# A change to a kernel

A Trainium2 kernel in raw Bass. Each change is traced through the code before it is run; then its result is given, and at the end why.

## The inputs

From the reference program:

~~~python
D_MODEL = 1024
BATCH = 1
SEQ = 256
DEPTH = 1
CHUNK = 64
N_ATTN_HEADS = 8
HEAD_DIM = 64
D_ATTN = N_ATTN_HEADS * HEAD_DIM
D_LRU = D_MODEL - D_ATTN
N_LRU_BLOCKS = 8
LRU_BLOCK = D_LRU // N_LRU_BLOCKS
CONV_WIDTH = 4
LRU_C = 8.0
N_IDX_HEADS = 8
IDX_DIM = 64
TOPK_MAX = 256
Q_BLOCK = 128
NUM_BUCKETS = 32
MAX_DISTANCE = 128
D_FF = 2816
N_MOD = 9
EPS = 1e-6
SPLIT_SIZES = (D_ATTN, D_ATTN, D_ATTN, N_IDX_HEADS * IDX_DIM, IDX_DIM, N_IDX_HEADS, D_LRU, D_LRU)
D_IN = sum(SPLIT_SIZES)
DEPTH_2 = 2
HGRN_WIDTH = D_MODEL // 4
HGRN_HEADS = HGRN_WIDTH // HEAD_DIM
HGRN_KEY_DIM = HEAD_DIM
HGRN_VAL_DIM = HEAD_DIM
HGRN_KEY_WIDTH = HGRN_HEADS * HGRN_KEY_DIM
HGRN_CHUNK = 64
ATTN_WIDTH = 3 * D_MODEL // 8
ATTN_HEADS = ATTN_WIDTH // HEAD_DIM
DILATED_PAIRS = ((128, 1), (512, 4), (2048, 16))
ATTN_BLOCK = 128
MAX_DISTANCE_2 = 2048
SSM_WIDTH = D_MODEL - HGRN_WIDTH - ATTN_WIDTH
SSM_HEADS = SSM_WIDTH // HEAD_DIM
SSM_GROUPS = 2
SSM_STATE = 128
SSM_CONV = 4
def setup_inputs(seed=0):
    out = dict(first_inputs(seed))
    for name, value in second_inputs(seed + 1).items():
        if name != "x":
            out[name + "_2"] = value
    return out
def setup_inputs(seed=0):
    import zlib
    import numpy as np
    out = dict(_drawn_inputs(seed))
    spreads = {}
    factors = {'lru_conv_b': 3.131,
     'lru_b_a': 8.0,
     'lru_b_i': 8.0,
     'hgrn_norm_w_2': 8.0,
     'q_norm_w_2': 8.0,
     'k_norm_w_2': 8.0,
     'rel_bias_2': 5.023,
     'ssm_conv_b_2': 3.081,
     'ssm_d_2': 8.0,
     'ssm_norm_w_2': 3.837,
     'ffn_norm_w_2': 8.0,
     'peer_w_query_2': 3.271,
     'peer_sub_keys_2': 3.271,
     'peer_down_2': 3.576,
     'peer_up_2': 3.219}
    for name, (base, spread) in spreads.items():
        noise = np.random.default_rng([zlib.crc32(name.encode()), seed]).standard_normal(out[name].shape)
        drawn = base * np.exp(spread * noise) if base else spread * noise
        out[name] = jnp.asarray(drawn.astype(out[name].dtype))
    for name, factor in factors.items():
        out[name] = (out[name] * factor).astype(out[name].dtype)
    return out
~~~

## The kernel

This version passes the check below. Parts that the changes do not touch are left out, as marked.

~~~python
from contextlib import ExitStack
import numpy as np
import concourse.bass as bass
from concourse import mybir
F32 = mybir.dt.float32
U32 = mybir.dt.uint32
BF16 = mybir.dt.bfloat16
F32R = mybir.dt.float32r
ALU = mybir.AluOpType
ACT = mybir.ActivationFunctionType
AX = mybir.AxisListType
P = 128
S = 256
TB = S // P
D = 1024
KC = D // P
# ... lines 17 to 19 left out
BANK = 512
# ... lines 21 to 23 left out
N_MOD = 9
HEADS = 8
# ... lines 26 to 28 left out
ADA_SLOTS = 4
ADA_TILES = 4
ABSENT, TAKEN = -3.0e38, -3.3e38
LAYERS = 2
A2 = 6
# ... lines 34 to 36 left out
K16 = 16
# ... lines 38 to 58 left out
FIRST, HOME = {}, []
for _name, _stored, _order in STREAM:
    FIRST[_name] = len(HOME)
# ... lines 62 to 69 left out
def columns(spec):
    at, out = 0, {}
    for name, n in spec:
        out[name] = at
        at += n
    return out, at
SMALL1 = [("b_ada", 72), ("pre_g", 24), ("post_g", 24), ("conv_w", 16), ("conv_b", 4), ("b_a", 4),
          ("b_i", 4), ("lam", 4), ("attn_g", 4), ("lru_g", 4), ("w_idx", 64), ("w_a", 256), ("w_i", 256), ("rel", 8), ("rel2", 6)]
SMALL2 = [("attn_norm", 8), ("ffn_norm", 8), ("mix_g", 8), ("qn", 1), ("kn", 1), ("conv_w", 28), ("conv_b", 7),
# ... lines 79 to 85 stand in the diff
def program(nc, wts, ada, c_row, small1, small2, consts, consts1, x_in, lb_in, normrow, experts, out):
    ctx = ExitStack()
    with ctx:
        def sb(name, shape, dt=F32, stack=ctx):
            return stack.enter_context(nc.sbuf_tensor(name, shape, dt))
        def sem(name):
            return ctx.enter_context(nc.semaphore(name))
        cst = sb("cst", [P, WC])
        x = sb("x", [P, TB, D])
        ring = sb("ring", [P, SLOTS, TILE])
        bias_d0 = sb("bias_d0", [P, A2, P])
        bias_d1 = sb("bias_d1", [P, A2, S])
# ... lines 98 to 101 left out
        PS = ctx.enter_context(nc.psum_tensor("PS", [P, 8, BANK], F32))
        strip_t5 = nc.dram_tensor("strip_t5", (P, HEADS * BANK), F32, kind="Internal").ap()
        strips_one = nc.dram_tensor("strips_one", (HEADS + A2, BANK), F32, kind="Internal").ap()
        strip_dil = nc.dram_tensor("strip_dil", (P, A2 * BANK), F32, kind="Internal").ap()
        def C(name, n=None, rows=P):
            w = dict(CONST)[name]
# ... lines 108 to 114 stand in the diff
            attn_root attn_normed attn_T attn_by_scalar lam_in lam_exp lru_conv lru_gates lru_gates_sig lru_rate lru_decay
            lru_mult_in lru_mult lru_root lru_gelu lru_out lru_sq lru_sumsq lru_merged
            chain_v smalls2_loaded layer_small norm_row_loaded
            in_sq in_root xn_ready xn_T hT_in u_copied hg_T lev_ready lev_done merged cross_copied dt_in dt_exp halo xb_T
            xT_ready conv_done xbc_silu rates_ready qk_sq qk_sums qk_root qk_normed qk_T qk_ready o_done o_sq o_root ssm_in
            ssm_copied cum_in cum_exp cum_T decay_exp w_ready ssm_y y_gated y_sq y_root logits_ready max_ready probs_ready
# ... lines 121 to 123 left out
            out_stored""".split()
# ... lines 125 to 127 left out
        ada_loaded = [sem(f"ada_loaded{i}") for i in range(ADA_SLOTS)]
        one = ExitStack()
        row1 = sb("row1", [P, D], stack=one)
        xn = sb("xn", [P, TB, D], stack=one)
        lgt1 = xn.rearrange("p a n -> p (a n)").rearrange("p (h n) -> p h n", h=HEADS)
        hT = sb("hT", [P, KC, S], stack=one)
# ... lines 134 to 138 left out
        cst1 = sb("cst1", [P, WC1], stack=one)
# ... lines 140 to 143 left out
        modr = sb("modr", [P, 72], stack=one)
        modc = sb("modc", [P, 72], stack=one)
        prea = sb("prea", [P, 24], stack=one)
# ... lines 147 to 156 left out
        cact = sb("cact", [P, D], stack=one)
        bias_t1 = sb("bias_t1", [P, HEADS, S], stack=one)
        scr1 = sb("scr1", [P, 4096], stack=one)
        early = sb("early", [P, ADA_SLOTS * TILE], stack=one)
        ada_ring = early.rearrange("p (a n) -> p a n", a=ADA_SLOTS)
# ... lines 162 to 179 left out
        hot = sb("hot", [P, 32, K16], stack=two)[:, :, :]
# ... lines 181 to 212 left out
        def o1(name, a=0, n=1, rows=P):
            return s1[0:rows, C1[name] + a:C1[name] + a + n]
# ... lines 215 to 240 left out
        def mixer_scalar(act, i):
            l, tb = divmod(i, TB)
            n = P * (tb + 1)
            def chunk(c):
                act.wait_ge(m["tiles_used"], FIRST[f"in_{i}"] + 2 * c + 2)
                return PS[:, c % 2, :]
            yield 1
            if i >= TB:
                act.wait_ge(m["x_added"], i - TB + 1)
            else:
                act.wait_ge(m["x_ready"], 5 + i)
                act.wait_ge(m["smalls2_loaded"], 32)
            if tb == 0:
                act.dma_start(wrow[:, :], normrow[l:l + 1, :].to_broadcast([P, D])).then_inc(m["norm_row_loaded"], 16)
            act.activation(flat(lgt)[:, 0:D], x[:, tb, :], ACT.Square, accum_out=mst[:, 0:1]).then_inc(m["in_sq"], 1)
            act.wait_ge(m["in_sq"], i + 1)
            act.activation(mst[:, 1:2], mst[:, 0:1], ACT.Sqrt, bias=C("eps"), scale=1.0 / D).then_inc(m["in_root"], 1)
            yield 6
            for b in (0, 1):
                act.wait_ge(m["xn_T"], 2 * i + b + 1)
                for c in range(4 * b, 4 * b + 4):
                    last = act.activation(hTm[:, c, :], PS[:, G2 + b, (c % 4) * P:(c % 4 + 1) * P], ACT.Copy,
                                          scale=o2(l, "attn_norm", c))
# ... lines 264 to 273 left out
            act.copy(u[:, 768:1280], a).then_inc(m["u_copied"], 1)
# ... lines 275 to 277 left out
            act.copy(u[:, 1280:1664], a[:, 0:384]).then_inc(m["u_copied"], 1)
            if tb:
                act.copy(xT[:, :, 0:3], xT[:, :, P:P + 3]).then_inc(m["halo"], 1)
# ... lines 281 to 283 left out
            act.activation(dts[:, 18:24], dts[:, 12:18], ACT.Exp, scale=-1.0).then_inc(m["dt_exp"], 1)
# ... lines 285 to 289 left out
            act.copy(xT[:, 4:7, 3:P + 3], PS[:, G5, 0:384].rearrange("p (a n) -> p a n", a=3)).then_inc(m["xT_ready"], 1)
            yield 30
            a = chunk(3)
            act.copy(u[:, 1664:2176], a).then_inc(m["u_copied"], 1)
# ... lines 294 to 296 left out
            act.copy(i_tok[:, tb, :], a[:, 256:512]).then_inc(m["u_copied"], 1)
# ... lines 298 to 305 left out
            if tb:
                yield 43
                act.wait_ge(m["lev_done"], LEV[i] + 9)
                act.copy(Wx.rearrange("p (b n) -> p b n", b=2), PS[:, G2:G2 + 2, 0:256]).then_inc(m["cross_copied"], 1)
            yield 46
            act.wait_ge(m["qk_sums"], i + 1)
            act.activation(mst[:, 16:28], mst[:, 4:16], ACT.Sqrt, bias=C("eps"), scale=1.0 / DH).then_inc(m["qk_root"], 1)
# ... lines 313 to 315 left out
            act.copy(sc[:, 0:256 * (tb + 1)], PS[:, G5, 0:256 * (tb + 1)]).then_inc(m["ssm_copied"], 1)
# ... lines 317 to 323 left out
            act.activation(kT[:, :, tb * P:(tb + 1) * P], PS[:, G2 + 1, 0:384].rearrange("p (a n) -> p a n", a=3), ACT.Copy,
                           scale=o2(l, "kn")).then_inc(m["qk_ready"], 1)
            yield 55
            act.wait_ge(m["o_done"], i + 1)
            for h in range(4):
                act.activation(osq[:, h * DH:(h + 1) * DH], PS[:, 1, h * DH:(h + 1) * DH], ACT.Square,
                               accum_out=mst[:, 28 + h:29 + h]).then_inc(m["o_sq"], 1)
            act.wait_ge(m["o_sq"], 4 * i + 4)
            act.activation(mst[:, 32:36], mst[:, 28:32], ACT.Sqrt, bias=C("eps"), scale=1.0 / DH).then_inc(m["o_root"], 1)
# ... lines 333 to 336 left out
            for h in range(M2):
                last = act.activation(E[:, h, :], PS[:, G4 + h // 3, (h % 3) * P:(h % 3 + 1) * P], ACT.Exp,
                                      bias=dts[:, 60 + h:61 + h])
            last.then_inc(m["decay_exp"], 1)
            def probs(h0, h1, part):
                act.wait_ge(m["max_ready"], 2 * i + part)
                for h in range(h0, h1):
                    last = act.activation(lgt[:, h, 0:n], lgt[:, h, 0:n], ACT.Exp, bias=mst[:, 48 + h:49 + h],
                                          accum_out=mst[:, 54 + h:55 + h])
# ... lines 346 to 353 left out
            act.copy(v_tok[:, tb, :], a[:, 128:512]).then_inc(m["u_copied"], 1)
            yield 69
            act.wait_ge(m["y_gated"], i + 1)
            for g in range(2):
                act.activation(Wx[:, 192 * g:192 * g + 192], mx[:, 640 + 192 * g:832 + 192 * g], ACT.Square,
                               accum_out=mst[:, 36 + g:37 + g]).then_inc(m["y_sq"], 1)
            act.wait_ge(m["y_sq"], 2 * i + 2)
            act.activation(mst[:, 38:40], mst[:, 36:38], ACT.Sqrt, bias=C("eps"), scale=1.0 / 192).then_inc(m["y_root"], 1)
            yield 70
            act.wait_ge(m["pa_T"], 2 * i + 1)
            act.copy(prA[:, 0:4 * n], flat(PS[:, G2:G2 + 2, :])[:, 0:4 * n]).then_inc(m["pa_copied"], 1)
            yield 72
            act.wait_ge(m["pa_T"], 2 * i + 2)
            act.copy(prB[:, 0:2 * n], PS[:, G4, 0:2 * n]).then_inc(m["pa_copied"], 1)
            yield 80
            for b in (0, 1):
                act.wait_ge(m["mix_T"], 2 * i + b + 1)
                for c in range(4 * b, 4 * b + 4):
                    last = act.activation(hTm[:, c, :], PS[:, G2 + b, (c % 4) * P:(c % 4 + 1) * P], ACT.Copy,
                                          scale=o2(l, "mix_g", c))
# ... lines 374 to 376 left out
            act.activation(flat(lgt)[:, 0:D], x[:, tb, :], ACT.Square, accum_out=mst[:, 2:3]).then_inc(m["out_sq"], 1)
            act.wait_ge(m["out_sq"], i + 1)
            act.activation(mst[:, 3:4], mst[:, 2:3], ACT.Sqrt, bias=C("eps"), scale=1.0 / D).then_inc(m["out_root"], 1)
            yield 96
            for b in (0, 1):
                act.wait_ge(m["h_T"], 2 * i + b + 1)
                act.copy(hTm[:, 4 * b:4 * b + 4, :], PS[:, G4 + b, :].rearrange("p (a n) -> p a n", a=4)).then_inc(m["hT_query"], 1)
            for c in range(2):
                yield 101 + 10 * c
                act.wait_ge(m["tiles_used"], FIRST[f"query_{i}"] + 2 * c + 2)
                act.copy(u[:, c * BANK:(c + 1) * BANK], PS[:, c, :]).then_inc(m["q_copied"], 1)
                yield 105 + 10 * c
                act.wait_ge(m["q_T"], 2 * i + c + 1)
                act.copy(u[:, D + c * BANK:D + (c + 1) * BANK], PS[:, G2 + c, :]).then_inc(m["qT_copied"], 1)
# ... lines 391 to 396 left out
        def mixer_tensor(pe, i, tile):
            l, tb = divmod(i, TB)
            n = P * (tb + 1)
            def turn(bank, src, n):
                for c in range(n):
                    last = pe.transpose(PS[:, bank, c * P:(c + 1) * P], src[:, c * P:(c + 1) * P], ident)
                return last
            def weights(name, c, part, n=BANK):
# ... lines 405 to 408 left out
                if part % 2:
                    last.then_inc(m["tiles_used"], 1)
# ... lines 411 to 425 left out
            turn(G2, mx[:, 0:512], 4).then_inc(m["xn_T"], 1)
            turn(G2 + 1, mx[:, 512:1024], 4).then_inc(m["xn_T"], 1)
# ... lines 428 to 445 left out
            turn(G4, u[:, 0:512], 4).then_inc(m["hg_T"], 1)
# ... lines 447 to 472 left out
            turn(G5, u[:, 1280:1664], 3).then_inc(m["xb_T"], 1)
# ... lines 474 to 522 left out
            turn(G2 + 1, u[:, 2048:2432], 3).then_inc(m["qk_T"], 1)
# ... lines 524 to 602 left out
            turn(G2, mx[:, 0:512], 4).then_inc(m["mix_T"], 1)
            turn(G2 + 1, mx[:, 512:1024], 4).then_inc(m["mix_T"], 1)
# ... lines 605 to 613 left out
            turn(G4, htok[:, tb, 0:512], 4).then_inc(m["h_T"], 1)
            turn(G5, htok[:, tb, 512:1024], 4).then_inc(m["h_T"], 1)
# ... lines 616 to 627 left out
            def query_turn(c):
                pe.wait_ge(m["q_copied"], 2 * i + c + 1)
                turn(G2 + c, u[:, c * BANK:(c + 1) * BANK], 4).then_inc(m["q_T"], 1)
# ... lines 631 to 652 left out
        def mixer_vector(v, V, i):
            l, tb = divmod(i, TB)
            n = P * (tb + 1)
            if i == 0:
                V(v.tensor_tensor(lbt[:, 4:6], lbt[:, 2:4], lbt[:, 0:2], ALU.subtract))
                v.sem_inc(m["layer_small"], 1)
# ... lines 659 to 664 stand in the diff
                V(v.memset(xT[:, :, 0:3], 0.0))
            v.wait_ge(m["in_root"], i + 1)
            V(v.reciprocal(mst[:, 1:2], mst[:, 1:2]))
            v.tensor_scalar(mx[:, :], x[:, tb, :], mst[:, 1:2], None, ALU.mult).then_inc(m["xn_ready"], 1)
            q, f, key = HB[:, 0:256], HB[:, 256:512], HB[:, 512:768]
            yield 16
            v.wait_ge(m["hg_T"], i + 1)
            V(v.tensor_copy(HB[:, 0:512], PS[:, G4, :]))
            if l and tb == 0:
                v.wait_ge(m["layer_small"], 2)
                V(v.tensor_scalar(lbt[:, 4:6], lbt[:, 6:8], -1.0, 1.0, ALU.mult, ALU.add))
# ... lines 676 to 680 left out
            v.tensor_scalar(key, f, -1.0, 1.0, ALU.mult, ALU.add).then_inc(m["lev_ready"], 1)
# ... lines 682 to 751 left out
            v.sem_inc(m["conv_done"], 1)
# ... lines 753 to 773 left out
            v.tensor_tensor(flat(lgt)[:, 768:1536].rearrange("p (h n) -> p h n", h=M2), da.unsqueeze(2).to_broadcast([P, M2, P]),
                            C("tri").unsqueeze(1).to_broadcast([P, M2, P]), ALU.mult).then_inc(m["rates_ready"], 1)
# ... lines 776 to 788 left out
            v.sem_inc(m["cum_in"], 1)
# ... lines 790 to 792 left out
            bias = bias_d1 if tb else bias_d0
            def maxima(h0, h1, part):
                v.wait_ge(m["logits_ready"], 2 * i + part)
                for h in range(h0, h1):
                    V.go(v.tensor_tensor_reduce(out=lgt[:, h, 0:n], in0=PS[:, G2 + h % 2, (h - h0) // 2 * n:(h - h0) // 2 * n + n],
                                                in1=bias[:, h, 0:n], scale=1.0, scalar=-3.0e38, op0=ALU.add, op1=ALU.max,
                                                accum_out=mst[:, 42 + h:43 + h]))
# ... lines 800 to 831 left out
            two_ = y.rearrange("p (g d) -> p g d", g=2)
# ... lines 833 to 839 left out
            for h in range(2):
                yield 86 + 4 * h
                v.wait_ge(m["tiles_used"], FIRST[f"out_{i}"] + 2 * h + 2)
# ... lines 843 to 890 left out
        def picks_vector(v, V, i, beside=None, opening=None):
            iota = C("iota")
# ... lines 893 to 902 left out
            def search(g, step):
# ... lines 904 to 929 left out
                elif step == 6:
                    V(v.scalar_tensor_tensor(topf[:, 208:224], topf[:, 176:192], float(NKEYS), topf[:, 192:208],
                                             ALU.mult, ALU.add))
                    if g >= 4:
                        v.wait_ge(m["ups_used"], K16 * (g - 3))
# ... lines 935 to 941 left out
            def dot(u, rr):
                for j in range(ROUND):
                    n = u * K16 + rr * ROUND + j
                    v.wait_ge(rows_loaded[n % RING], 16 * (n // RING + 1))
                    v.tensor_tensor_reduce(out=downs[:, n % RING, :], in0=downs[:, n % RING, :],
                                           in1=htok[:, tb, :], scale=1.0, scalar=0.0, op0=ALU.mult,
                                           op1=ALU.add, accum_out=dots[:, rr % 2, j:j + 1]).then_inc(m["dots_done"], 1)
# ... lines 949 to 955 left out
            def sum_of(i):
                v.wait_ge(m["ups_used"], PICKS * (i + 1))
                v.tensor_tensor(x[:, i % TB, :], x[:, i % TB, :], flat(PS[:, ACC:ACC + 2, :]), ALU.add).then_inc(m["x_added"], 1)
# ... lines 959 to 987 left out
        def picks_pool(pool):
            def gather(l, k, a):
                pool.indirect_dma_start(pairs_of_rows[:, k % RING, :, :].rearrange("p c n -> p (c n)"), None,
                                        experts.rearrange("l e d -> (l e) d"),
                                        bass.IndirectOffsetOnAxis(pick_idx[:, a, k:k + 1], 0),
                                        element_offset=l * NKEYS * NKEYS * 2 * D).then_inc(rows_loaded[k % RING], 16)
            def unit(l, a, it):
# ... lines 995 to 997 left out
                for k in range(K16):
                    if not (opening and k < RING):
                        pool.wait_ge(m["ups_used"], u * K16 + k - RING + 1)
                    if opening and k == RING - 3:
                        pool.wait_ge(m["tiles_used"], LATE[-1] + 1)
                    pool.sem_inc(m["gather_starts"], 1)
                    gather(l, k, a)
            for l in range(LAYERS):
                for a in range(4):
                    unit(l, a, 0)
                with pool.Fori(1, UNITS // 4) as it:
                    for a in range(4):
                        unit(l, a, it)
# ... lines 1011 to 1018 stand in the diff
                sp.dma_start(ring[:, n % SLOTS, 0:w], wts[HOME[n], :, 0:w]).then_inc(tile_loaded[n % SLOTS], 16)
            for tb in range(TB):
                sp.wait_ge(m["x_added"], MIXERS - TB + tb + 1)
                sp.dma_start(out[0, tb * P:(tb + 1) * P, :], x[:, tb, :]).then_inc(m["out_stored"], 16)
            sp.wait_ge(m["out_stored"], 16 * TB)
        @block.gpsimd
        def _(pool):
            for n in range(ADA_SLOTS):
                pool.dma_start(ada_ring[:, n, :], ada[n]).then_inc(ada_loaded[n], 16)
            with pool.Fori(1, N_MOD) as it:
                for j in range(ADA_SLOTS):
                    pool.wait_ge(m["mod_added"], it * 2 * ADA_SLOTS + (2 * (j + 1) - 2 * ADA_SLOTS))
                    pool.dma_start(ada_ring[:, j, :], ada[bass.ds(it * ADA_SLOTS + j, 1)].rearrange("a p n -> (a p) n"))\
                        .then_inc(ada_loaded[j], 16)
# ... lines 1033 to 1041 left out
        def _(act):
            squares = Count(m["sq_done"])
            def mean_square(src, n, col, width, done, out=junk):
                act.activation(out[:, 0:n], src, ACT.Square, accum_out=stat[:, col:col + 1]).then_inc(m["sq_done"], 1)
                act.wait_ge(m["sq_done"], squares.next())
                act.activation(stat[:, col + 1:col + 2], stat[:, col:col + 1], ACT.Sqrt, bias=C("eps"), scale=1.0 / width)\
                    .then_inc(m[done], 1)
            def pre(k, tb):
                if k:
                    act.wait_ge(m["x_ready"], 2 * (k - 1) + tb + 1)
                mean_square(x[:, tb, :], D, 4 * k + 2 * tb, D, "x_root")
            def post(i, tb, done, bank):
                act.wait_ge(m["tiles_used"], done)
# ... lines 1055 to 1062 stand in the diff
                                          scale=prea[:, 8 * k + c:8 * k + c + 1])
                last.then_inc(m["hT_by_scalar"], 1)
            def gain_row(i, bank):
                act.wait_ge(m["rows_summed"], i + 1)
# ... lines 1067 to 1091 stand in the diff
            def ffn(f, name):
                g = FT * f
                n0 = FIRST[name]
                def tile(j, it, first):
                    k = it * 4 + j
                    act.wait_ge(m["tiles_used"], k + (n0 + 1))
                    if not first:
                        act.wait_ge(m["act_ready"], k + (g - 3))
                    act.activation(silu[:, j, :], PS[:, j, 0:S], ACT.Silu).then_inc(m["gate_silu"], 1)
# ... lines 1101 to 1109 left out
            for strip, h0, heads in ((strip_t5, 0, HEADS), (strip_dil, HEADS, A2)):
                act.dma_start(strip, strips_one[h0:h0 + heads, :].rearrange("h n -> (h n)").unsqueeze(0)
                              .to_broadcast([P, heads * BANK])).then_inc(m["strips_spread"], 16)
# ... lines 1113 to 1128 left out
            act.activation(lam[:, 1, :], lam[:, 0, :], ACT.Exp, scale=-1.0).then_inc(m["lam_exp"], 1)
            def proj(t):
                act.wait_ge(m["tiles_used"], (FIRST["in1"] if t < 9 else FIRST["in1b"] - 9) + t + 1)
# ... lines 1132 to 1147 left out
            def relus(part):
                act.wait_ge(m["idx_logits"], part + 1)
                act.wait_ge(m["idx_added"], (0, 8, 12)[part])
                act.activation(relu, flat(PS[:, 2:4, :]), ACT.Relu, scale=DH ** -0.5).then_inc(m["idx_relu"], 1)
# ... lines 1152 to 1156 left out
            act.activation(widx[:, :, :], PS[:, 5, 0:16].rearrange("p (a n) -> p a n", a=TB), ACT.Copy,
                           scale=float(HEADS) ** -0.5).then_inc(m["v_copied"], 1)
# ... lines 1159 to 1170 left out
            for c in range(4):
                act.activation(scr1[:, 3072 + c * S:3072 + (c + 1) * S], scr1[:, 1024 + c * S:1024 + (c + 1) * S], ACT.Exp,
                               scale=lam[:, 6, c:c + 1]).then_inc(m["lru_decay"], 1)
            act.wait_ge(m["lru_decay"], 4)
            for c in range(4):
                act.activation(scr1[:, 1024 + c * S:1024 + (c + 1) * S], scr1[:, 1024 + c * S:1024 + (c + 1) * S], ACT.Tanh,
                               scale=lam[:, 7, c:c + 1]).then_inc(m["lru_decay"], 1)
# ... lines 1178 to 1180 left out
            act.activation(scr1[:, 1024:2048], scr1[:, 1024:2048], ACT.Sqrt).then_inc(m["lru_mult"], 1)
            proj(8)
            def probs(h0, h1, tb, part):
                n = P * (tb + 1)
                act.wait_ge(m["row_max"], part)
                lg = lgt1 if tb else lgt0
                for h in range(h0, h1):
                    last = act.activation(lg[:, h, 0:n], lg[:, h, 0:n], ACT.Exp, bias=nmax[:, 8 * tb + h:8 * tb + h + 1],
                                          accum_out=sums[:, 8 * tb + h:8 * tb + h + 1])
                last.then_inc(m["exp_ready"], 1)
            def turned(part, bank, dst):
                act.wait_ge(m["probs_T"], part)
                act.copy(dst, flat(PS[:, bank:bank + 2, :])).then_inc(m["probs_copied"], 1)
# ... lines 1194 to 1196 left out
            def attn_evacuate(tb):
                act.wait_ge(m["attn_T"], tb + 1)
                for c in range(4):
                    last = act.activation(mT[:, c, tb * P:(tb + 1) * P], PS[:, 4 + tb, c * P:(c + 1) * P], ACT.Copy,
                                          scale=o1("attn_g", c))
                last.then_inc(m["attn_by_scalar"], 1)
            act.wait_ge(m["tiles_used"], FIRST["v1_1"] + 2)
            act.copy(v_sb[:, 1, :], PS[:, 5, :]).then_inc(m["v1_copied"], 1)
# ... lines 1205 to 1217 left out
            act.activation(scr1[:, 2048:3072], scr1[:, 0:1024], ACT.Square).then_inc(m["lru_sq"], 1)
# ... lines 1219 to 1236 left out
        def _(pe):
            def tile(n, it=None):
                pe.wait_ge(tile_loaded[n % SLOTS], 16 * (n // SLOTS + 1) if it is None
                           else it * 16 + 16 * (n // SLOTS + 1))
                return ring[:, n % SLOTS, :]
# ... lines 1242 to 1245 left out
            def channel_tile(w, bank, groups=2):
                for g in range(groups):
                    last = chain(PS[:, bank, g * S:(g + 1) * S],
                                 [(w[:, k * 256 + g * P:k * 256 + (g + 1) * P], hT[:, k, :]) for k in range(KC)])
                return last
            def turn(k, tb):
                pe.wait_ge(m["normed"], 2 * k + tb + 1)
                for half in range(2):
                    for c in range(4):
# ... lines 1255 to 1263 stand in the diff
                                     postc[:, 8 * i + c:8 * i + c + 1].to_broadcast([P, P]), ident, start=True, stop=True)
                last.then_inc(m["rows_summed"], 1)
            def gate_up(f):
                n0, g = FIRST[("gu1", "gu2")[f]], FT * f
                def step(j, it, first):
                    w = tile(n0 + j, None if first else it)
# ... lines 1270 to 1276 stand in the diff
                        step(j, it, False)
                for j in range(FT % 4):
                    step(j, FT // 4, False)
            def tokens(n, src, tb, t, bank, first, last_):
                w = tile(n)
                for k in range(2):
                    for half in range(2):
                        last = pe.matmul(PS[:, bank + half, :], src[:, 2 * t + k, tb * P:(tb + 1) * P],
                                         w[:, k * D + half * BANK:k * D + (half + 1) * BANK],
                                         start=first and k == 0, stop=last_ and k == 1, skip_group_check=True)
                last.then_inc(m["tiles_used"], 1)
            def down(f, tb, t0, t1):
                name = ("dn1", "dn2")[f]
                for t in range(t0, t1):
                    if tb == 0 and t in (0, 10):
# ... lines 1292 to 1317 stand in the diff
                for k in range(k0, k1):
                    w = tile(FIRST[f"v1_{tb}"] + k // 4)
                    last = pe.matmul(PS[:, 4 + tb, :], hT[:, k, tb * P:(tb + 1) * P], w[:, k % 4 * BANK:(k % 4 + 1) * BANK],
                                     start=k == 0, stop=k == KC - 1, skip_group_check=True)
                    if k % 4 == 3:
                        last.then_inc(m["tiles_used"], 1)
                return last
            def index_weights(tb):
                hT_ready(1, tb)
# ... lines 1327 to 1333 left out
            def proj(t):
# ... lines 1335 to 1337 left out
                channel_tile(w, t % 2, 2 if t < 10 else 1).then_inc(m["tiles_used"], 1)
# ... lines 1339 to 1347 left out
            def index(part):
# ... lines 1349 to 1351 left out
                if part:
                    pe.wait_ge(m["idx_relu"], part)
# ... lines 1354 to 1426 left out
            def out_proj(tb, half):
                for t in (0, 1):
                    tokens(FIRST["out1"] + 4 * half + 2 * tb + t, mT, tb, 2 * half + t, 2 * tb, half == t == 0, half == t == 1)
            def attn_turn(tb):
                pe.wait_ge(m["attn_normed"], tb + 1)
                for c in range(4):
                    last = pe.transpose(PS[:, 4 + tb, c * P:(c + 1) * P], attn[:, tb, c * P:(c + 1) * P], ident)
                last.then_inc(m["attn_T"], 1)
            attn_turn(0)
            pe.wait_ge(m["proj_copied"], 11)
# ... lines 1437 to 1442 stand in the diff
            pe.wait_ge(m["attn_by_scalar"], 2)
            out_proj(1, 0)
# ... lines 1445 to 1451 stand in the diff
                turn(2, tb)
            for tb in range(TB):
                hT_ready(2, tb)
            gate_up(1)
            pe.wait_ge(m["rows_ready"], 3)
            down(1, 0, 0, 11)
            def late(t, halves=(0, 1)):
                w = tile(LATE[t])
                for k in halves:
                    for half in range(2):
                        last = pe.matmul(PS[:, 6 + half, :], actT[:, 2 * t + k, P:S], w[:, k * D + half * BANK:k * D + (half + 1) * BANK],
                                         start=t == k == 0, stop=t == 10 and k == 1, skip_group_check=True)
                if 1 in halves:
                    last.then_inc(m["tiles_used"], 1)
# ... lines 1466 to 1471 stand in the diff
            first.to(71)
            late(3, (1,))
            first.to(74)
            late(4, (0,))
            first.to(78)
            late(4, (1,))
# ... lines 1478 to 1482 left out
            pe.wait_ge(m["x_ready"], 6)
# ... lines 1484 to 1487 left out
        def _(v):
            V = Chain(v, m["chain_v"])
            def normalize(k, tb):
                v.wait_ge(m["x_root"], 2 * k + tb + 1)
                r = stat[:, 4 * k + 2 * tb + 1:4 * k + 2 * tb + 2]
                V(v.reciprocal(r, r))
                v.tensor_scalar(xn[:, tb, :], x[:, tb, :], r, None, ALU.mult).then_inc(m["normed"], 1)
            def post(i, tb, bank):
                v.wait_ge(m["y_root_fb"], 2 * i + tb + 1)
                r = stat[:, 13 + 4 * i + 2 * tb:14 + 4 * i + 2 * tb]
                V(v.reciprocal(r, r))
                v.wait_ge(m["rows_ready"], i + 1)
                y = rows[2] if i == 2 and tb else xn[:, tb, :]
# ... lines 1501 to 1507 stand in the diff
                                           ALU.mult, ALU.add)
                last.then_inc(m["hT_by_vector"], 1)
            def chunk_of(j, n):
                q, k = divmod(n, 2)
                v.wait_ge(ada_loaded[q], j * 16 + 16)
                w = ada_ring[:, q, k * D:(k + 1) * D]
                v.tensor_tensor_reduce(out=w, in0=w, in1=cact[:, :], scale=1.0, scalar=0.0, op0=ALU.mult, op1=ALU.add,
                                       accum_out=modr[:, 8 * j + n:8 * j + n + 1]).then_inc(m["mod_added"], 1)
            def ffn_tile(f, j, it):
# ... lines 1517 to 1519 left out
                v.tensor_tensor(dst, silu[:, j, :], PS[:, j, S:2 * S], ALU.mult).then_inc(m["act_ready"], 1)
            def log1p(dst, u, t1, t2):
# ... lines 1522 to 1526 left out
                for k in (15, 13, 11, 9, 7, 5, 3):
                    V(v.scalar_tensor_tensor(dst, dst, 2.0 / k, t2, ALU.add, ALU.mult))
                V(v.scalar_tensor_tensor(dst, dst, 2.0, t1, ALU.add, ALU.mult))
            def pre_columns(s):
                V(v.scalar_tensor_tensor(prea[:, 8 * s:8 * s + 8], modc[:, 24 * s + 8:24 * s + 16], 1.0,
                                         o1("pre_g", 8 * s, 8), ALU.add, ALU.mult))
            def post_columns(s):
                V(v.scalar_tensor_tensor(postc[:, 8 * s:8 * s + 8], modc[:, 24 * s + 16:24 * s + 24],
                                         1.0 if s == 1 else 0.5, o1("post_g", 8 * s, 8), ALU.mult, ALU.mult))
# ... lines 1536 to 1555 stand in the diff
                ffn_tile(0, k % 4, k // 4)
                if k == 18:
                    columns(2, N_MOD)
                    for i in range(3):
                        post_columns(i)
                        if i:
                            pre_columns(i)
                    v.sem_inc(m["post_cols"], 3)
# ... lines 1564 to 1570 left out
            v.tensor_tensor(lam[:, 0, :], o1("lam", 0, 4), lam[:, 2, :], ALU.max).then_inc(m["lam_in"], 1)
# ... lines 1572 to 1576 left out
            v.sem_inc(m["lru_rate"], 1)
            v.wait_ge(m["strips_stored"], 32)
            v.wait_ge(m["chunk_loaded"], 16)
            def conv(c):
# ... lines 1581 to 1586 left out
                v.sem_inc(m["lru_conv"], 1)
            def index(tb):
                n = P * (tb + 1)
                for h in range(HEADS):
                    v.wait_ge(m["idx_relu"], tb + 1 + (tb and h // 4))
                    if h:
                        v.wait_ge(m["idx_added"], tb * HEADS + h)
# ... lines 1594 to 1597 left out
                    v.scalar_tensor_tensor(score[:, h % 2, 0:n], relu[:, a:a + n], widx[:, tb, h:h + 1], prev,
                                           ALU.mult, ALU.add).then_inc(m["idx_added"], 1)
                v.wait_ge(m["idx_added"], HEADS * (tb + 1))
# ... lines 1601 to 1625 left out
            def maxima(h0, h1, tb, bank, part):
                n = P * (tb + 1)
                v.wait_ge(m["bias_masked"], tb + 1)
                v.wait_ge(m["logits_made"], part)
                b = bias_t1 if tb else bias_t0
                for h in range(h0, h1):
                    a = (h - h0) // 2 * n
                    V.go(v.tensor_tensor_reduce(out=(lgt1 if tb else lgt0)[:, h, 0:n], in0=PS[:, bank + h % 2, a:a + n], in1=b[:, h, 0:n], scale=1.0,
                                                scalar=-3.0e38, op0=ALU.add, op1=ALU.max,
                                                accum_out=rmax[:, 8 * tb + h:8 * tb + h + 1]))
# ... lines 1636 to 1638 left out
            def attended(tb):
                v.wait_ge(m["values_summed"], tb + 1)
                V(v.reciprocal(rsum[:, :], sums[:, 8 * tb:8 * tb + 8]))
                v.tensor_tensor(attn[:, tb, :].rearrange("p (h d) -> p h d", h=HEADS), PS[:, 4 + tb, :].rearrange("p (h d) -> p h d", h=HEADS),
                                rsum[:, :].unsqueeze(2).to_broadcast([P, HEADS, DH]), ALU.mult).then_inc(m["attn_scaled"], 1)
# ... lines 1644 to 1676 left out
            v.wait_ge(m["x_ready"], 5)
# ... lines 1678 to 1690 left out
def constants():
    c = np.zeros((P, WC), np.float32)
    c1 = np.zeros((P, WC1), np.float32)
# ... lines 1694 to 1698 left out
    rel = np.arange(BANK) - (S - 1)
    hot = np.zeros((32, BANK))
    hot[buckets_t5(rel), np.arange(BANK)] = 1
    put(c1, CC1, "t5", hot)
    dist = -rel
    hot = np.zeros((33, BANK))
    hot[buckets_dilated(np.maximum(dist, 0)), np.arange(BANK)] = 1
    count = ((dist >= 0) & (dist <= 128)).astype(int) + ((dist >= 0) & (dist % 4 == 0)) + ((dist >= 0) & (dist % 16 == 0))
    hot[32] = np.where(count > 0, np.log(np.maximum(count, 1)), NEG)
# ... lines 1708 to 1716 left out
    put(c, CC, "iota", np.tile(np.arange(K16), (P, 1)))
# ... lines 1718 to 1729 left out
def token_tiles_of(w):
    return w.reshape(-1, 2, P, D).transpose(0, 2, 1, 3).reshape(-1, P, TILE)
def gate_up(g, u):
    both = np.stack([g.reshape(KC, P, FT, P), u.reshape(KC, P, FT, P)], axis=3)
    return both.transpose(2, 1, 0, 3, 4).reshape(FT, P, TILE)
def col(v):
    return v.reshape(-1, P).T
def kernel(**inputs):
    import concourse.bacc as bacc
# ... lines 1739 to 1745 stand in the diff
            w = a["w_in"][0]
            q, k, v, qi, ki, wi, xl, gl = np.split(w, [512, 1024, 1536, 2048, 2112, 2120, 2632], axis=1)
            pad = np.zeros((D, 128), np.float32)
            qk = np.stack([q.reshape(D, 4, P), k.reshape(D, 4, P)], 2).reshape(D, 8 * P)
            ffn += [v.reshape(2, 4, P, 512).transpose(0, 2, 1, 3).reshape(2, P, TILE),
                    channel_tiles(np.concatenate([qi, ki, ki, xl, qk, gl, pad], 1)), token_tiles_of(a["w_out"][0])]
        tiles += ffn
    for l in range(LAYERS):
        w = a["w_in_2"][l]
        hq, hf, hi, hg, aq, ak, av, sz, xbc, sdt = np.split(w, [256, 512, 768, 1024, 1408, 1792, 2176, 2560, 3456], axis=1)
# ... lines 1756 to 1781 left out
    consts, consts1 = constants()
# ... lines 1783 to 1793 left out
~~~

## The check

Each version is built for the chip and then run in the instruction-level simulator with its race detector on. The run must end, and the outputs must be finite and agree with the reference within bounds. A version can fail by a data race, a semaphore race, a deadlock, NaN or inf, wrong values, a read of memory that it has not written, or a refusal by the build. The simulator fills memory that was never written with NaN and refuses most reads of bytes that still belong to an earlier tile.

## Change 1, to the kernel above

~~~diff
--- before.py
+++ after.py
@@ -79,7 +79,9 @@
           ("dt_b", 6), ("a_log", 6), ("d", 6), ("keys", 256)]
 C1, W1 = columns(SMALL1)
 C2, W2 = columns(SMALL2)
-CONST = [("ident", P), ("ones", P), ("tri", P), ("trineg", P), ("hmask", 7 * P), ("iota", K16), ("eps", 1)]
+CONST = [("ident", P), ("eps", 1), ("iota", K16), ("ones", P), ("tri", P), ("trineg", P), ("hmask", 7 * P)]
+EARLY = P + 1 + K16
+WAVE = 3
 CONST1 = [("t5", BANK), ("dil", BANK), ("chunk", TB * S)]
 CC1, WC1 = columns(CONST1)
 CC, WC = columns(CONST)
@@ -108,7 +110,7 @@
             return cst[0:rows, CC[name]:CC[name] + (w if n is None else n)]
         ident = C("ident")
         flat = lambda a: a.rearrange("p a n -> p (a n)")
-        names = """tiles_used x_loaded smalls_loaded consts_loaded strip_loaded x_ready sq_done x_root y_root_fb normed fb_T hT_by_vector
+        names = """first_turned first_cols first_hT tiles_used x_loaded smalls_loaded consts_loaded strip_loaded x_ready sq_done x_root y_root_fb normed fb_T hT_by_vector
             hT_by_scalar c_loaded chunk_loaded c_act mod_added post_cols rows_summed rows_ready strips_summed strips_copied
             strips_stored strips_spread bias_loaded gate_silu act_ready proj_copied v_summed v_copied v1_copied idx_logits idx_relu idx_added
             mask_ready bias_masked logits_made row_max exp_ready probs_T probs_copied values_summed attn_scaled
@@ -659,6 +661,7 @@
                 for k in range(LAYERS):
                     V(v.tensor_scalar(stat[:, 40 + k:41 + k], o2(k, "qn"), DH ** -0.5, None, ALU.mult))
                 V(v.tensor_copy(id16, ident))
+                v.wait_ge(m["consts_loaded"], 32)
                 V(v.tensor_copy(neg16, C("trineg")))
             yield 3
             if tb == 0:
@@ -1011,8 +1014,9 @@
         block = ctx.enter_context(nc.Block())
         @block.sync
         def _(sp):
-            sp.wait_ge(m["mod_added"], 2 * ADA_TILES + 6)
             for n in range(TILES):
+                if n <= WAVE:
+                    sp.wait_ge(m["mod_added"], (1, 5, 9, 14)[n])
                 if n >= SLOTS:
                     sp.wait_ge(m["tiles_used"], n - SLOTS + 1)
                 w = 4 * NARROW if n in PACKED else TILE
@@ -1055,8 +1059,8 @@
                 mean_square(flat(PS[:, bank:bank + 2, :]), D, 12 + 4 * i + 2 * tb, D, "y_root_fb",
                             flat(lgt) if i == 2 and tb else junk)
             def evacuate(k, tb):
-                act.wait_ge(m["post_cols"], (1, 3, 4)[k])
-                act.wait_ge(m["fb_T"], 4 * k + 2 * tb + 2)
+                act.wait_ge(m["post_cols"], k + 1)
+                act.wait_ge(m["fb_T"], 4 * (k - 1) + 2 * tb + 2)
                 for c in range(4, KC):
                     last = act.activation(hT[:, c, tb * P:(tb + 1) * P], PS[:, 2 * tb + 1, (c - 4) * P:(c - 3) * P],
                                           ACT.Identity, bias=modc[:, 24 * k + c:24 * k + c + 1],
@@ -1067,25 +1071,36 @@
                 act.copy(rows[i], flat(PS[:, bank:bank + 2, :])).then_inc(m["rows_ready"], 1)
             act.dma_start(cact[:, :], c_row.to_broadcast([P, D])).then_inc(m["c_loaded"], 16)
             act.dma_start(x[:, :, :], x_in.rearrange("b (t p) d -> p (b t) d", p=P)).then_inc(m["x_loaded"], 16)
+            act.dma_start(cst[:, 0:EARLY], consts[:, 0:EARLY]).then_inc(m["consts_loaded"], 16)
             act.dma_start(s1[:, :], small1).then_inc(m["smalls_loaded"], 16)
-            act.dma_start(cst[:, :], consts).then_inc(m["consts_loaded"], 16)
             act.dma_start(cst1[0:33, 0:2 * BANK], consts1[0:33, 0:2 * BANK]).then_inc(m["strip_loaded"], 16)
             act.wait_ge(m["c_loaded"], 16)
             act.activation(cact[:, :], cact[:, :], ACT.Silu).then_inc(m["c_act"], 1)
+            act.wait_ge(m["x_loaded"], 16)
             act.wait_ge(m["consts_loaded"], 16)
-            act.wait_ge(m["x_loaded"], 16)
             for tb in range(TB):
                 pre(0, tb)
-            act.wait_ge(m["smalls_loaded"], 16)
+            def first_hT(c):
+                act.wait_ge(m["first_cols"], c + 1)
+                act.wait_ge(m["first_turned"], c + 1)
+                act.activation(hT[:, c, :], PS[:, 4 + c // 2, c % 2 * S:(c % 2 + 1) * S], ACT.Identity,
+                               bias=modc[:, c:c + 1], scale=prea[:, c:c + 1]).then_inc(m["first_hT"], 1)
+            def strip(part, rows_):
+                act.wait_ge(m["strips_summed"], part + 1)
+                act.copy(scr1[0:rows_, part * BANK:(part + 1) * BANK], PS[0:rows_, 3, :]).then_inc(m["strips_copied"], 1)
+            for c in range(3):
+                first_hT(c)
+            strip(0, HEADS)
+            first_hT(3)
+            first_hT(4)
+            strip(1, A2)
+            for c in range(5, KC):
+                first_hT(c)
             act.wait_ge(m["mod_added"], 16)
+            act.dma_start(cst[:, EARLY:], consts[:, EARLY:]).then_inc(m["consts_loaded"], 16)
             act.dma_start(cst1[:, 2 * BANK:], consts1[:, 2 * BANK:]).then_inc(m["chunk_loaded"], 16)
             act.dma_start(s2[:, :, :], small2).then_inc(m["smalls2_loaded"], 16)
             act.dma_start(lbt[:, 0:4], lb_in).then_inc(m["smalls2_loaded"], 16)
-            for tb in range(TB):
-                evacuate(0, tb)
-            act.wait_ge(m["strips_summed"], 2)
-            act.copy(scr1[0:HEADS, 0:BANK], PS[0:HEADS, 6, :]).then_inc(m["strips_copied"], 1)
-            act.copy(scr1[0:A2, BANK:2 * BANK], PS[0:A2, 7, :]).then_inc(m["strips_copied"], 1)
             act.wait_ge(m["strips_copied"], 2)
             act.dma_start(strips_one[0:HEADS, :], scr1[0:HEADS, 0:BANK]).then_inc(m["strips_stored"], 16)
             act.dma_start(strips_one[HEADS:HEADS + A2, :], scr1[0:A2, BANK:2 * BANK]).then_inc(m["strips_stored"], 16)
@@ -1255,9 +1270,30 @@
                         last = pe.transpose(PS[:, 2 * tb + half, c * P:(c + 1) * P],
                                             xn[:, tb, (4 * half + c) * P:(4 * half + c + 1) * P], ident)
                     last.then_inc(m["fb_T"], 1)
+            def first_turn():
+                pe.wait_ge(m["normed"], TB)
+                for c in range(KC):
+                    for tb in range(TB):
+                        a = c % 2 * S + tb * P
+                        last = pe.transpose(PS[:, 4 + c // 2, a:a + P], xn[:, tb, c * P:(c + 1) * P], ident)
+                    last.then_inc(m["first_turned"], 1)
+            def wave(j, c0, c1):
+                w = tile(FIRST["gu1"] + j)
+                for c in range(c0, c1):
+                    pe.wait_ge(m["first_hT"], c + 1)
+                    for g in range(2):
+                        last = pe.matmul(PS[:, j, g * S:(g + 1) * S], w[:, c * 256 + g * P:c * 256 + (g + 1) * P], hT[:, c, :],
+                                         start=c == g == 0, stop=c == KC - 1, skip_group_check=True)
+                if c1 == KC:
+                    last.then_inc(m["tiles_used"], 1)
+            def strip(part, name, heads, rows_, hot):
+                if part:
+                    pe.wait_ge(m["strips_copied"], part)
+                pe.matmul(PS[0:heads, 3, :], o1(name, 0, heads, rows_), cst1[0:rows_, CC1[hot]:CC1[hot] + BANK],
+                          start=True, stop=True).then_inc(m["strips_summed"], 1)
             def hT_ready(k, tb):
-                pe.wait_ge(m["hT_by_vector"], 2 * k + tb + 1)
-                pe.wait_ge(m["hT_by_scalar"], 2 * k + tb + 1)
+                pe.wait_ge(m["hT_by_vector"], 2 * (k - 1) + tb + 1)
+                pe.wait_ge(m["hT_by_scalar"], 2 * (k - 1) + tb + 1)
             def gain_row(i, bank):
                 for c in range(KC):
                     last = pe.matmul(PS[:, bank + c // 4, (c % 4) * P:(c % 4 + 1) * P],
@@ -1270,7 +1306,7 @@
                     if not first:
                         pe.wait_ge(m["act_ready"], it * 4 + (g + j - 3))
                     channel_tile(w, j).then_inc(m["tiles_used"], 1)
-                for j in range(4):
+                for j in range(0 if f else WAVE, 4):
                     step(j, 0, True)
                 with pe.Fori(1, FT // 4) as it:
                     for j in range(4):
@@ -1292,26 +1328,31 @@
                         pe.wait_ge(m["act_ready"], FT * (f + 1) - (0 if t else 2))
                     tokens(FIRST[name] + 11 * tb + t, actT, tb, t, 4 + 2 * tb, t == 0, t == 10)
             pe.wait_ge(m["consts_loaded"], 16)
-            for tb in range(TB):
-                turn(0, tb)
+            first_turn()
+            wave(0, 0, 3)
             pe.wait_ge(m["smalls_loaded"], 16)
             pe.wait_ge(m["strip_loaded"], 16)
-            for bank, name, heads, rows_, hot in ((6, "rel", HEADS, 32, "t5"), (7, "rel2", A2, 33, "dil")):
-                pe.matmul(PS[0:heads, bank, :], o1(name, 0, heads, rows_), cst1[0:rows_, CC1[hot]:CC1[hot] + BANK],
-                          start=True, stop=True).then_inc(m["strips_summed"], 1)
-            for tb in range(TB):
-                hT_ready(0, tb)
+            strip(0, "rel", HEADS, 32, "t5")
+            wave(1, 0, 3)
+            for c in (3, 4):
+                wave(0, c, c + 1)
+                wave(1, c, c + 1)
+            strip(1, "rel2", A2, 33, "dil")
+            wave(2, 0, 5)
+            for c in range(5, KC):
+                for j in range(WAVE):
+                    wave(j, c, c + 1)
+            pe.wait_ge(m["strips_copied"], 2)
             gate_up(0)
             down(0, 0, 0, 10)
-            pe.wait_ge(m["post_cols"], 2)
+            pe.wait_ge(m["post_cols"], 1)
             pe.wait_ge(m["act_ready"], FT)
             gain_row(0, 2)
             down(0, 0, 10, 11)
-            pe.wait_ge(m["strips_copied"], 2)
             down(0, 1, 0, 8)
             turn(1, 0)
             down(0, 1, 8, 11)
-            pe.wait_ge(m["post_cols"], 3)
+            pe.wait_ge(m["post_cols"], 2)
             pe.wait_ge(m["rows_ready"], 1)
             gain_row(1, 2)
             def values_of(tb, k0, k1):
@@ -1437,6 +1478,7 @@
             pe.wait_ge(m["attn_by_scalar"], 1)
             out_proj(0, 0)
             pe.wait_ge(m["lru_sq"], 1)
+            pe.wait_ge(m["consts_loaded"], 32)
             chain(PS[:, 6, 0:S], [(C("ones"), scr1[:, 2048 + c * S:2048 + (c + 1) * S]) for c in range(4)])\
                 .then_inc(m["lru_sumsq"], 1)
             attn_turn(1)
@@ -1445,7 +1487,7 @@
             pe.wait_ge(m["lru_merged"], 1)
             out_proj(0, 1)
             out_proj(1, 1)
-            pe.wait_ge(m["post_cols"], 4)
+            pe.wait_ge(m["post_cols"], 3)
             gain_row(2, 4)
             for tb in range(TB):
                 pe.wait_ge(m["x_ready"], 3 + tb)
@@ -1466,6 +1508,7 @@
             for t in range(3):
                 late(t)
             pe.wait_ge(m["smalls2_loaded"], 32)
+            pe.wait_ge(m["consts_loaded"], 32)
             first = Beside(mixer_tensor(pe, 0, tile))
             first.to(63)
             late(3, (0,))
@@ -1501,7 +1544,7 @@
                 V(v.scalar_tensor_tensor(y, flat(PS[:, bank:bank + 2, :]), r, rows[i], ALU.mult, ALU.mult))
                 v.tensor_tensor(x[:, tb, :], x[:, tb, :], y, ALU.add).then_inc(m["x_ready"], 1)
             def evacuate(k, tb):
-                v.wait_ge(m["fb_T"], 4 * k + 2 * tb + 1)
+                v.wait_ge(m["fb_T"], 4 * (k - 1) + 2 * tb + 1)
                 for c in range(4):
                     last = v.tensor_scalar(hT[:, c, tb * P:(tb + 1) * P], PS[:, 2 * tb, c * P:(c + 1) * P],
                                            prea[:, 8 * k + c:8 * k + c + 1], modc[:, 24 * k + c:24 * k + c + 1],
@@ -1536,20 +1579,31 @@
             def columns(j0, j1):
                 v.wait_ge(m["mod_added"], 8 * j1)
                 V(v.tensor_tensor(modc[:, 8 * j0:8 * j1], modr[:, 8 * j0:8 * j1], o1("b_ada", 8 * j0, 8 * (j1 - j0)), ALU.add))
+            def pair_sums(c):
+                v.wait_ge(ada_loaded[c % ADA_SLOTS], 16 * (c // ADA_SLOTS) + 16)
+                for e in range(2):
+                    w = ada_ring[:, c % ADA_SLOTS, e * D:(e + 1) * D]
+                    v.tensor_tensor_reduce(out=w, in0=w, in1=cact[:, :], scale=1.0, scalar=0.0, op0=ALU.mult, op1=ALU.add,
+                                           accum_out=modr[:, 8 * e + c:8 * e + c + 1]).then_inc(m["mod_added"], 1)
+            def pair_columns(c):
+                v.wait_ge(m["mod_added"], 2 * c + 2)
+                two_ = lambda t: t.rearrange("p (e n) -> p e n", e=2)[:, :, c:c + 1]
+                V(v.tensor_tensor(two_(modc[:, 0:16]), two_(modr[:, 0:16]), two_(o1("b_ada", 0, 16)), ALU.add))
+                v.scalar_tensor_tensor(prea[:, c:c + 1], modc[:, 8 + c:9 + c], 1.0, o1("pre_g", c), ALU.add, ALU.mult)\
+                    .then_inc(m["first_cols"], 1)
             v.wait_ge(m["c_act"], 1)
-            for n in range(8):
-                chunk_of(0, n)
+            pair_sums(0)
+            pair_sums(1)
             v.wait_ge(m["x_loaded"], 16)
             for tb in range(TB):
                 normalize(0, tb)
-            for n in range(8):
-                chunk_of(1, n)
             v.wait_ge(m["smalls_loaded"], 16)
-            columns(0, 2)
-            pre_columns(0)
-            v.sem_inc(m["post_cols"], 1)
-            for tb in range(TB):
-                evacuate(0, tb)
+            pair_columns(0)
+            pair_columns(1)
+            for c in range(2, KC):
+                pair_sums(c)
+                pair_columns(c)
+            v.wait_ge(m["first_cols"], KC)
             for k in range(FT):
                 for c in range(16 + 3 * k, min(19 + 3 * k, 8 * N_MOD)):
                     chunk_of(c // 8, c % 8)
@@ -1739,7 +1793,9 @@
     from concourse.bass_utils import run_bass_kernel_spmd
     a = {k: np.asarray(v) for k, v in inputs.items()}
     tiles = []
-    ada = np.concatenate([token_tiles_of(w.T) for w in np.split(a["w_ada"][0], N_MOD, axis=1)], 0)
+    mods = [w.T for w in np.split(a["w_ada"][0], N_MOD, axis=1)]
+    mods[0:2] = [np.stack([w.reshape(KC, P, D) for w in mods[0:2]], 1).reshape(2 * D, D)]
+    ada = np.concatenate([token_tiles_of(w) for w in mods], 0)
     for f in (1, 2):
         ffn = [gate_up(a[f"ffn{f}_w_gate"][0], a[f"ffn{f}_w_up"][0]), token_tiles_of(a[f"ffn{f}_w_down"][0])]
         if f == 1:
~~~

### Trace

1. The diff, in order.
- `CONST` is reordered; `EARLY = 128 + 1 + 16 = 145` and `WAVE = 3` are new.
- Semaphores `first_turned`, `first_cols`, `first_hT` are added.
- `mixer_vector` waits `consts_loaded` 32 before reading `trineg`.
- SP paces tiles 0..3 on `mod_added` 1, 5, 9, 14.
- ACT `evacuate` thresholds shift for `post_cols` and `fb_T`.
- ACT opening: `cst` loads in two pieces; `first_hT` reads banks 4..7 and writes `hT`; `strip` reads bank 3 and writes `scr1`.
- PE: `first_turn` (banks 4..7), `wave` (banks 0..2), `strip` (bank 3), shifted `hT_ready`; `gate_up(0)` starts at j=3; waits on 32 are added.
- Vector: `pair_sums`, `pair_columns`.
- Host: the first two blocks of `ada` are interleaved.

2. Constants. Columns 0..144 hold ident, eps and iota. The second DMA is issued after ACT has itself waited `consts_loaded` 16, so 16 can only mean the first piece. This respects the Trainium skill's DMA warning that two transfers in flight on one semaphore can fill each other's count. Late columns: `ones` sits behind the added 32 in PE, the PE mixer behind another, and `trineg` behind one on the vector engine. Uses in left-out lines cannot be judged.

3. Host layout against `pair_sums`. `np.stack([...], 1)` gives (8, 2, 128, 1024), so tile c holds block c of mod 0, then block c of mod 1. `pair_sums(c)` writes `modr[:, 8 * e + c]`: c=0 gives columns 0 and 8, c=5 gives 5 and 13, c=7 gives 7 and 15. The total remains 8 + 28 = 36 tiles. The values match the former order.

4. Refill of `ada_ring`. Pool for it=1, j=0 waits 8 + 2 - 8 = 2, which is both halves of slot 0 used. `pair_sums(4)` waits `ada_loaded[0]` at 32, which is that refill. Last, c=7 uses slot 3 at 32. `chunk_of(2, 0)` then waits 48, the it=2 load. The counts agree.

5. `pair_columns`. It waits `mod_added` 2c+2 before reading `modr`; `V(...)` completes `modc` before the `prea` operation, in the same form as `normalize`. The column view is [P,2,1] on all three operands. `first_cols` rises on the `prea` write, after `modc`, so ACT's bias and scale are both written.

6. Renumbered counts. `post_cols` now gets only `sem_inc(..., 3)` at k == 18, and every printed wait is at most 3. `fb_T` loses the four increments of `turn(0)`, and 4(k-1)+2tb+1 or +2 fits: k=1, tb=0 gives 1 and 2; k=2, tb=1 gives 7 and 8. `hT_by_*` loses two, matching `2 * (k - 1) + tb + 1`. `normed` keeps 2k+tb+1, since `normalize(0, tb)` still increments it twice.

7. Removed ACT wait on `smalls_loaded`: does ACT later read `s1` unordered? ACT waits `first_cols`, which the vector engine raises only after its own `smalls_loaded` wait. The order carries over. The removed vector wait on `fb_T` guarded the vector engine's own PSUM reads in `evacuate(0, tb)`; a later overwrite of `xn` is ordered elsewhere. `post` writes `xn` only after `y_root_fb`, which follows PE's later `tiles_used`, so the `first_turn` reads are past.

8. `wave` accumulation. Bank j: c=0, g=0 has start=True and clears the bank's bits; c=0, g=1 has start=False on cleared columns and overwrites; c=1..7 add. Banks 0, 1, 2 hold one group sequence each, and `strip` uses bank 3. `tiles_used` rises at c=7 for j=0, 1, 2 in order, so `ffn`'s wait k+1 and SP's slot release hold. The Fori body waits on `act_ready` as before.

9. Deadlock. PE `wave(0,0,3)` needs `first_hT` 3, and ACT does c=0,1,2 with no dependency on waves. PE `strip(0)` follows, then ACT copies it. PE next needs `first_hT` 4 and 5, which ACT issues next. PE `strip(1)` then runs and ACT copies it. Tiles 1, 2, 3 need `mod_added` 5, 9, 14, which the vector engine reaches without PE. `strips_copied` 2 guards bank 3 before j=3. No cycle appears.

10. Banks 4..7 between PE and ACT. Writer: `last = pe.transpose(PS[:, 4 + c // 2, a:a + P], ...)` with `a = c % 2 * S + tb * P`, then `last.then_inc(m["first_turned"], 1)`. Reader: `act.wait_ge(m["first_turned"], c + 1)`, then `PS[:, 4 + c // 2, c % 2 * S:(c % 2 + 1) * S]`. For c=0 the reader goes at 1 and reads bank 4 columns 0..255. PE then runs c=1, writing bank 4 columns 256..511. The columns differ, but bank and partitions are the same. Is there another line that holds one back?

11. Candidates for that ordering. ACT also waits `first_cols` 1. The vector engine raises it after the two normalizations and the `smalls_loaded` wait, with two [P,2]- or [P,1]-sized operations. PE's only start condition is `pe.wait_ge(m["normed"], TB)`. `first_cols` therefore says nothing about PE having finished c=1, and PE does not look at `first_hT` until `wave`. The bank-4 pair is unordered, and c=2 against 3 (bank 5) has the same shape. Odd c is safe, as the bank is then full.

12. What that costs. The Trainium skill's PSUM page says collisions are per bank × 32-partition quadrant, disjoint columns included, and asks that PSUM be guarded by bank, not by address. Timing makes overlap plausible for c=0: two tiny vector operations follow `normed` while PE still has the third and fourth of sixteen transposes to do. The c=2 pair waits for full 1024-wide sums, so it is mostly separated by time, though not by any semaphore.

13. PE reuse of banks 4..7 by `down`: PE has waited `first_hT` 8 in the waves, so all ACT reads are over. `evacuate(1)` overwrites `hT` only after `turn(1)`, behind the gate matmuls in PE order.

14. Weighing. Values, counts and progress all check out. The one open place is ACT's read of the even half of a bank while PE may be writing its odd half, since the wait is c+1 where the bank is shared by c and c+1. It depends on the check seeing conflicts by bank rather than by bytes; at byte level everything is ordered. The forecast is a PSUM bank conflict, held with moderate confidence.

Verdict before the run: it fails with a data race (chance of passing: 46 in 100).

### Result

The version failed with a data race.

~~~text
PsumBankConflict: PSUM bank conflict (core 0): Activation READ(PS) and the earlier PE WRITE(PS) both use PSUM bank 4, partitions 0-31, and nothing orders them: the earlier instruction is PE instruction #4 and engine Activation is only synchronized with PE instructions through #2.
Prior Instruction I-4532 :  PE Matmult out=[dt.float32@PS_set+2432:[[4096, 128], [1, 128]]] in=[dt.float32@cst_set:[[1425, 128], [1, 128]], dt.float32@xn_set+1152:[[2048, 128], [1, 128]]] start_tensor_calc=True stop_tensor_calc=True is_transpose=True tile_size=(128, 128) tile_position=(0, 0)  update:S[first_turned]++1
Current Instruction I-2115 : ACT Activation wait:S[first_turned]>=1 out=[dt.float32@hT_set:[[2048, 128], [1, 256]]] in=[dt.float32@PS_set+2048:[[4096, 128], [1, 256]], dt.float32@modc_set:[[72, 128], [1, 1]], dt.float32@prea_set:[[24, 128], [1, 1]], 0] func=ActivationFunctionType.Identity  update:S[first_hT]++1
~~~

## Trying a fix

Steps 10 and 11 found this: offset 2432 is bank 4 plus 384, hence `c = 1`, `tb = 1`, PE #4; ACT's `first_turned` 1 covers only #2. The wait must count both transposed chunks of the bank, for every pair.

~~~diff
--- before.py
+++ after.py
@@ -1083,5 +1083,5 @@
             def first_hT(c):
                 act.wait_ge(m["first_cols"], c + 1)
-                act.wait_ge(m["first_turned"], c + 1)
+                act.wait_ge(m["first_turned"], c // 2 * 2 + 2)
                 act.activation(hT[:, c, :], PS[:, 4 + c // 2, c % 2 * S:(c % 2 + 1) * S], ACT.Identity,
                                bias=modc[:, c:c + 1], scale=prea[:, c:c + 1]).then_inc(m["first_hT"], 1)
~~~

The thresholds become 2, 2, 4, 4, 6, 6, 8, 8, so each bank is fully written before ACT reads it. `first_turn` raises the semaphore to 8 without waiting on any ACT read, so no cycle or unreachable count arises. The main remaining risk is a hidden fault in lines left out, such as an early read of the constants loaded late; the printed counts agree, which favours a pass. Chance of passing: 84 in 100.

The patched version passed the check.

The pass confirms that with both chunks of a bank counted, the check finds no conflict there and no second fault; the patched version was not run on a chip. The patch cures the fault and keeps the split opening. It gives up the overlap of ACT's even-chunk read with PE's odd-chunk transposes in the same bank. Raising `first_turned` once per bank in `first_turn`, with matching waits, would be another place to mend.

## Why change 1 failed

The rule that decides the case is in the message and in the Trainium skill's PSUM page: engines conflict by bank and 32-partition quadrant, disjoint columns included. Before the change, the `evacuate(0, tb)` pair waited on `fb_T`, raised after all four transposes of a bank.

On a chip an overlap raises `PSUM_COLLISION` and can corrupt the read, by that page; whether the timing overlaps there was not run.

The trace in hindsight. Steps 10 to 12 decided it, and they hold on the point that counts: the wait of c+1 leaves the odd chunk's writes unordered against the even chunk's read. One sentence is too strong: step 11 calls `normed` PE's only start condition, while `pe.wait_ge(m["consts_loaded"], 16)` also stands before `first_turn()`; that wait does not order the bank-4 pair either.

The result settles step 14's doubt whether the check sees conflicts by bank rather than by bytes. Step 12's closeness in time was an estimate. The message reports missing order, which needs no timing. Step 2 left uses of the late constants in left-out lines open, and step 5 relied on `V(...)`, whose class is not printed. The patched version shows that neither fails this check.

To carry over. When evacuation is split so that several chunks share one PSUM bank and 32-partition quadrant, check that each read is ordered against every access by another engine to that bank and quadrant, not just to the reader's own columns. The order may come from the reader's wait, or from a wait that holds the later write until the read is done.
